# A change to a kernel

A Trainium2 kernel in raw Bass. Each change is traced through the code before it is run; then its result is given, and at the end why.

## The inputs

From the reference program:

~~~python
D_MODEL = 1024
BATCH = 1
SEQ = 512
DEPTH = 2
GRID_W = 64
NUM_MIXERS = 2
HEAD_DIM = 64
MIX_WIDTH = D_MODEL
A_HEADS = MIX_WIDTH // HEAD_DIM
A_WIN_ROWS = 8
A_WIN_COLS = 16
B_Q_HEADS = MIX_WIDTH // HEAD_DIM
B_KV_HEADS = 4
B_QBLK = 128
ROPE_THETA = 10000.0
ROPE_SECTION = HEAD_DIM // 2
PLE_DIM = 256
NORM_EPS = 1e-6
DEPTH_2 = 1
NSA_HEADS = 8
NSA_KV = 2
NSA_REP = NSA_HEADS // NSA_KV
RWKV_HEADS = 8
NSA_WIDTH = NSA_HEADS * HEAD_DIM
RWKV_WIDTH = RWKV_HEADS * HEAD_DIM
MIX_WIDTH_2 = NSA_WIDTH + RWKV_WIDTH
KV_WIDTH = NSA_KV * HEAD_DIM
ROPE_DIM = HEAD_DIM // 4
ROPE_THETA_2 = 500000.0
CMP_BLOCK = 32
CMP_STRIDE = 16
CMP_HIDDEN = 256
SEL_BLOCK = 64
SEL_TOPK = 8
WINDOW = 512
Q_BLOCK = 128
DECAY_RANK = 64
ICLR_RANK = 64
RWKV_SHIFT_WIDTH = 3 * RWKV_WIDTH + DECAY_RANK + ICLR_RANK
IN_SIZES = (NSA_WIDTH, KV_WIDTH, KV_WIDTH, KV_WIDTH, KV_WIDTH, KV_WIDTH, KV_WIDTH,
            3 * NSA_HEADS, NSA_WIDTH, RWKV_SHIFT_WIDTH, RWKV_WIDTH)
RMS_EPS = 1e-6
def setup_inputs(seed=0):
    out = dict(first_inputs(seed))
    for name, value in second_inputs(seed + 1).items():
        if name != "x":
            out[name + "_2"] = value
    return out
def setup_inputs(seed=0):
    import zlib
    import numpy as np
    out = dict(_drawn_inputs(seed))
    spreads = {}
    factors = {'norm_g': 5.456,
     'a_rpb': 6.865,
     'b_q_norm': 8.0,
     'b_k_norm': 8.0,
     'ple_norm_g': 12.869,
     'cmp_pos_k_2': 8.0,
     'cmp_w1_k_2': 3.064,
     'cmp_w2_k_2': 2.768,
     'cmp_pos_v_2': 5.071,
     'decay_up_2': 8.0,
     'k_k_2': 21.249,
     'gn_w_2': 2.815,
     'gn_b_2': 7.459}
    for name, (base, spread) in spreads.items():
        noise = np.random.default_rng([zlib.crc32(name.encode()), seed]).standard_normal(out[name].shape)
        drawn = base * np.exp(spread * noise) if base else spread * noise
        out[name] = __import__('jax').numpy.asarray(drawn.astype(out[name].dtype))
    for name, factor in factors.items():
        out[name] = (out[name] * factor).astype(out[name].dtype)
    return out
~~~

## The kernel

This version passes the check below. Parts that the changes do not touch are left out, as marked.

~~~python
import math
from contextlib import ExitStack
import numpy as np
import concourse.bass as bass
from concourse import mybir
F32 = mybir.dt.float32
F32R = mybir.dt.float32r
BF16 = mybir.dt.bfloat16
I32 = mybir.dt.int32
ALU = mybir.AluOpType
ACT = mybir.ActivationFunctionType
X = mybir.AxisListType.X
P = 128
D = 1024
T = 512
NT = T // P
KB = D // P
# ... lines 18 to 30 left out
    parts, at, n = [], {}, 0
# ... lines 32 to 34 left out
        at[name] = (n, a.shape[1])
# ... lines 36 to 75 left out
def program(nc, A, out):
    ctx = ExitStack()
    with ctx:
# ... lines 79 to 90 left out
        hT = sb2("hT", [P, KB, T], (0, KB * T))
# ... lines 92 to 95 left out
        stat = sb("stat", [P, 640])
# ... lines 97 to 102 left out
        bank = [ctx.enter_context(nc.psum_tensor(f"bank{b}", [P, 512], F32)) for b in range(NBANK)]
        x_kept = nc.dram_tensor("x_kept", [NT, P, D], F32, kind="Internal").ap()
        scratch = nc.dram_tensor("rpb_rows", [16, 1024], F32, kind="Internal").ap()
        def C(name):
            o, n = CAT[name]
            return cst[:, o:o + n]
        def ap(base, dims, off=0):
            return bass.AP(base.tensor, base.offset + off, [list(base.ap[0])] + [list(d) for d in dims])
# ... lines 111 to 113 left out
        ident = C("ident")
# ... lines 115 to 133 left out
        halves, HI, splits = [], {}, []
# ... lines 135 to 197 left out
        filled = sem("filled")
# ... lines 199 to 219 left out
        def S(name):
            if name not in made:
                made[name] = sem(name)
            return made[name]
        order, slot, J, who, nth, count = [], {}, {}, {}, {}, {"a": 0, "v": 0}
        def take(eng, key):
            eng.wait_ge(filled, J[key] + 1)
            return bank[slot[key]]
        given = {"a": 0, "v": 0}
        def give(ins, key):
            given[who[key]] += 1
            assert nth[key] == given[who[key]], (key, nth[key], given)
            ins.then_inc(drained[who[key]], 1)
        def evacuated(eng, key):
            eng.wait_ge(drained[who[key]], nth[key])
        qT = area(0, 4096).rearrange("p (j t) -> p j t", j=8)
        kT = area(4096, 4096).rearrange("p (j t) -> p j t", j=8)
        va = area(8192, 4096).rearrange("p (i n) -> p i n", i=NT)
# ... lines 238 to 240 left out
        ptA = area(16384, 4096).rearrange("p (b e h d) -> p b e h d", b=2, e=2, h=2)
        pA = area(21504, 4096).rearrange("p (b d) -> p b d", b=8)
        ext = area(25600, 1024).rearrange("p (b d) -> p b d", b=2)
        bias = [area(20480, 512), area(20992, 512), area(26624, 512), area(27136, 512)]
# ... lines 245 to 247 left out
        hTf = hT[:, :, :].rearrange("p k t -> p (k t)")
# ... lines 249 to 310 left out
        AR = hT[:, :, :].rearrange("p (j i) t -> p (j i t)", j=4).rearrange("p (j i a t) -> p j i a t", j=4, i=4, a=2)
# ... lines 312 to 325 left out
        mixB = hT[:, :, :].rearrange("p (j h) t -> p j h t", h=2)[:, :, 0, :]
        PC = stat[:, 544:576].rearrange("p (j c) -> p j c", j=4)
# ... lines 328 to 340 left out
        def _(pe):
            def begin(key, consumer, apart=False):
                n = len(order)
                if n >= NBANK:
                    evacuated(pe, order[n - NBANK])
                order.append(key)
                if not apart:
                    opened.append(key)
                slot[key], who[key] = n % NBANK, consumer
                return bank[slot[key]]
            opened = []
            def end(ins, key=None):
                key = key or opened.pop(0)
                J[key] = len(J)
                count[who[key]] += 1
                nth[key] = count[who[key]]
                ins.then_inc(filled, 1)
            def mm(o, l, r, start, stop):
                return nc.tensor.matmul(o, l, r, start=start, stop=stop)
            def need(name):
                n = HI[name]
                pe.wait_ge(raw_loaded[n % NRAW], 16 * (n // NRAW + 1))
            def turn_half(tag, i, hf, src):
                b = begin((tag, i, hf), "v")
                for q in range(4):
                    o = (4 * hf + q) * P
                    ins = nc.tensor.transpose(b[:, q * P:(q + 1) * P], src[:, o:o + P], ident)
# ... lines 368 to 372 left out
            def need3(name):
                pe.wait_ge(s_wlo, splits.index(HI[name]) + 1)
            def used3(name):
                half_last[HI[name]] = len(J) - 1
            def three(o, left, right, start, stop):
                mm(o, left[0], right[0], start, False)
                mm(o, left[0], right[1], False, False)
                return mm(o, left[1], right[0], False, stop)
# ... lines 381 to 416 left out
            def out_proj(tag, l):
# ... lines 418 to 420 left out
                for n in range(4):
# ... lines 422 to 430 left out
                    if n == 0:
                        pe.wait_ge(s_p[l], 16 * NT)
                        for k in range(2):
                            b = begin(("pT", l, k), "v")
                            for i in range(NT):
                                ins = nc.tensor.transpose(b[:, i * P:(i + 1) * P], p_tm[:, i, k * P:(k + 1) * P], ident)
# ... lines 437 to 461 left out
            end(nc.tensor.transpose(b[:, 0:P], vrow[:, :], ident))
# ... lines 463 to 482 left out
            def scoresA(j):
                for hf in range(2):
                    b = [begin(("AS", 4 * j + 2 * hf + e), "v") for e in range(2)]
                    last = [None, None]
                    for m in range(2):
                        t = 2 * hf + m
                        for e in range(2):
                            q, k = qT[64 * e:64 * e + 64, j, :], kT[64 * e:64 * e + 64, j, :]
                            l = q[:, P * t:P * t + P]
                            r = k[:, P * t:P * t + 256] if t < 3 else ap(k, [(384, 2), (1, P)])
                            last[e] = mm(b[e][:, m * 256:(m + 1) * 256], l, r, True, True)
                    for ins in last:
                        end(ins)
# ... lines 496 to 522 stand in the diff
                if j < 8:
                    scoresA(j)
# ... lines 525 to 530 stand in the diff
            act = act3("norm1")
            for n in range(10):
                need3(("B", n))
                if n == 0:
                    head("norm1", lambda i, ready: tm3(("B", 0, i), "a", W3(("B", 0)), i, 0, act, ready=ready))
                elif n < 6:
                    for i in range(NT):
                        tm3(("B", n, i), "a", W3(("B", n)), i, 0, act)
                else:
                    for s in range(2):
                        fm3(("B", n, s), "v", ("B", n), s * P, act)
                used3(("B", n))
            for i in range(NT):
                pe.wait_ge(S("B_rope"), i + 1)
                pe.wait_ge(S("B_rope_k"), i + 1)
                for hf in range(2):
                    b = begin(("BqT", i, hf), "a")
                    for q in range(4):
                        o = (4 * hf + q) * P
                        ins = nc.tensor.transpose(b[:, q * P:(q + 1) * P], qB[:, i, o:o + P], ident)
                    end(ins)
                b = begin(("BkT", i), "a")
                for g in range(4):
                    ins = nc.tensor.transpose(b[:, g * P:(g + 1) * P], kD[:, i, g * P:(g + 1) * P], ident)
                end(ins)
            evacuated(pe, ("BkT", NT - 1))
            def scoresB(s):
                for m in range(4):
                    j, i, e = s // 2, 2 * (s % 2) + m // 2, 64 * (m % 2)
                    b = begin(("BS", 4 * s + m), "a")
                    end(mm(b[:, :], qT[e:e + 64, j, i * P:(i + 1) * P], kTB[e:e + 64, j // 2, :], True, True))
            def transB(s):
                for m in range(4):
# ... lines 564 to 566 left out
                    for k in range(4):
                        ins = nc.tensor.transpose(b[:, k * P:(k + 1) * P], pB[u % 8][:, k * P:(k + 1) * P], ident)
                    end(ins)
            def pvB(s):
# ... lines 571 to 573 left out
                for k in range(4):
                    for e in range(2):
                        ins = mm(b[64 * e:64 * e + 64, 0:256], vB[:, k, g * 64:g * 64 + 64], ptB[:, s % 2, e, k, :],
# ... lines 577 to 612 left out
            for n, name in enumerate(("W1K", "W1V")):
# ... lines 614 to 617 left out
                for ii in range(16):
                    ins = mm(b[0:64, 0:256], fl[:, n, ii * 64:ii * 64 + 64], W((name, ii // 8))[:, ii % 8, :],
# ... lines 620 to 623 left out
                if n == 0:
                    evacuated(pe, "bg")
                    b = begin("bgT", "a")
                    for i in range(NT):
                        ins = nc.tensor.transpose(b[:, i * 24:i * 24 + 24], thC[0:24, 0, i * P:(i + 1) * P],
                                                  ident[0:24, 0:24])
                    end(ins)
            pe.wait_ge(S("C_rope"), 4)
            for i in range(NT):
                for name, src in (("qp", q2), ("qr", q2r)):
                    b = begin((name, i), "a")
                    for j in range(4):
                        ins = nc.tensor.transpose(b[:, j * P:(j + 1) * P], src[:, i, j * P:(j + 1) * P], ident)
                    end(ins)
                b = begin(("kz", i), "a")
                for m in range(4):
                    ins = nc.tensor.transpose(b[:, m * P:(m + 1) * P], kd[:, i, m // 2, (m % 2) * P:(m % 2) * P + P], ident)
# ... lines 641 to 643 left out
            for m in range(4):
                ins = nc.tensor.transpose(b[:, m * 64:m * 64 + 64], hid_t[:, m // 2, (m % 2) * P:(m % 2) * P + P],
                                          ident[0:64, 0:64])
            end(ins)
            def scores_c(i):
                b = begin(("cs", i), "v")
                for h in range(8):
                    ins = mm(b[:, h * 32:h * 32 + 32], qTp[:, h // 2, i * P:(i + 1) * P], kcz[:, h // 4, h % 2, :],
                             True, True)
                end(ins)
            def trans_c(i):
                pe.wait_ge(S("C_pc"), i + 1)
                b = begin(("ct", i), "a")
                for g in range(2):
                    ins = nc.tensor.transpose(b[:, g * P:(g + 1) * P], smC[:, i % 2, g * P:(g + 1) * P], ident)
# ... lines 659 to 669 left out
            for blk in range(2):
                ins = mm(b[0:64, 0:64], w2[:, 0, blk, :], hid[:, 0, blk * 64:blk * 64 + 64], blk == 0, blk == 1)
            end(ins)
            b = begin("vcmp", "v")
            for g in range(2):
                for blk in range(2):
                    ins = mm(b[0:32, g * 64:g * 64 + 64], hid[:, 1, blk * 64 + g * 32:blk * 64 + g * 32 + 32],
# ... lines 677 to 691 left out
            def scoresN(s):
                bs = []
                for m in range(4):
                    j, i, brs, e = cell(s, m)
                    n, nb, es = (i + 1) * P, len(brs), slice(64 * e, 64 * e + 64)
                    b = begin(("NS", 4 * s + m), "a")
                    k = ap(kz[es, brs[0], j // 2, e, :], [(2048, nb), (1, n)])
                    mm(b[:, 0:nb * n].rearrange("p (b n) -> p b n", b=nb), qTr[es, j, i * P:(i + 1) * P], k, True, False)
                    bs.append(b)
                for m, b in enumerate(bs):
                    j, i, brs, e = cell(s, m)
                    nb = len(brs)
                    end(mm(ap(b[:, :], [((i + 1) * P, nb), (1, P)], i * P), identb[:, :],
                           ap(causalb[:, :], [(0, nb), (1, P)]), False, True))
            def transN(s):
                for m in range(4):
# ... lines 708 to 711 left out
                    for k in range(len(brs) * (i + 1)):
                        ins = nc.tensor.transpose(b[:, k * P:(k + 1) * P], pN[u % 8][:, k * P:(k + 1) * P], ident)
                    end(ins)
            def pvN(s):
# ... lines 716 to 720 left out
                for e in range(2):
                    mm(b[64 * e:64 * e + 64, 0:w], vcz[:, g, (2 * j + e) % 4, :], pTc[:, g, t0:t0 + w], True, False)
                for c in range(2):
                    _, i, brs, _ = cell(s, 2 * c)
                    o = i * P - t0
                    for q in range(len(brs) * (i + 1)):
                        br, k = brs[q // (i + 1)], q % (i + 1)
                        for e in range(2):
                            ins = mm(b[64 * e:64 * e + 64, o:o + P], vS[:, k, br, g * 64:g * 64 + 64],
# ... lines 730 to 748 left out
            def head_sums(key, src):
                b = begin(key, "v")
                for i in range(NT):
                    for j in range(4):
                        c = (4 * i + j) * 2
                        ins = mm(b[:, c:c + 2], src[:, j, i * P:(i + 1) * P], C("heads"), True, True)
                end(ins)
            def spread(key, j):
                b = begin((key, j), "v")
                for i in range(NT):
                    o = (4 * i + j) * P
                    ins = nc.tensor.transpose(b[:, i * P:(i + 1) * P], bx[:, o:o + P], ident)
# ... lines 761 to 763 left out
            for j in range(4):
                b = begin(("W", j), "a")
                end(mm(b[:, :], wa[0:64, j * P:(j + 1) * P], wdad[0:64, :], True, True))
            for j in range(4):
                b = begin(("A_", j), "a")
                end(mm(b[:, :], wa[64:128, j * P:(j + 1) * P], wdad[64:128, :], True, True))
# ... lines 770 to 879 left out
            def state_outputs(i):
                b = begin(("Y2", i), "v")
                for c in range(2):
                    for h in range(8):
                        e, j = 64 * (h % 2), h // 2
                        o = j * P + 64 * c
                        ins = mm(b[e:e + 64, o:o + 64], Sst[e:e + 64, (2 * i + c) % 4, j * 64:j * 64 + 64],
                                 RHO[e:e + 64, j, 64 * c:64 * c + 64], True, True)
                end(ins)
            def token_major(i):
                ti = slice(i * P, (i + 1) * P)
                for n, src in enumerate((lambda j: AR[:, j, i, 0, :], lambda j: aF[:, j, ti], lambda j: iP[:, j, ti],
                                         lambda j: vF[:, j, ti])):
                    b = begin(("tm", i, n), "a")
                    for j in range(4):
                        ins = nc.tensor.transpose(b[:, j * P:(j + 1) * P], src(j), ident)
                    end(ins)
            def values(i):
                evacuated(pe, ("tm", i, 3))
                evacuated(pe, ("gr", i, 1, 1))
                b = begin(("X", i), "a")
                for h in range(8):
                    for cs in halves_c:
                        ins = mm(b[cs, h * CH:h * CH + CH], BX[cs, i % 2, h, 2, :], vtm[cs, h * 64:h * 64 + 64], True, True)
                end(ins)
            def turned(i):
                evacuated(pe, ("Q4", i))
                b = begin(("QT", i), "a")
                for h in range(8):
                    for cs in halves_c:
                        ins = mm(b[cs, h * CH:h * CH + CH], Qb[cs, h, :], C("ident64")[cs, :], True, True)
                end(ins)
            co = {}
            def out_part(half, n, i, pieces=4):
# ... lines 914 to 922 left out
                for k in range(k0, k0 + pieces):
                    ins = mm(b[:, :], src[:, k, i * P:(i + 1) * P], w[:, k, :], k == 0, k == 3)
# ... lines 925 to 927 left out
            def mean_job(i):
                evacuated(pe, ("Y2", i))
                b = begin(("gm", i), "v")
                end(mm(b[:, :].rearrange("p (j t) -> p j t", j=4), C("headmean"), yF[:, :, i * P:(i + 1) * P], True, True))
            def square_job(i):
                pe.wait_ge(S("R_gsq"), i + 1)
                b = begin(("gs", i), "v")
                for j in range(4):
                    ins = mm(b[:, 2 * j:2 * j + 2], sqg[:, j * P:(j + 1) * P], C("heads"), True, True)
                end(ins)
            def spread_job(i):
                pe.wait_ge(S("R_gx"), i + 1)
                b = begin(("gb", i), "v")
                for j in range(4):
                    ins = nc.tensor.transpose(b[:, j * P:(j + 1) * P], bxg[:, j * P:(j + 1) * P], ident)
# ... lines 943 to 948 left out
            values(0)
# ... lines 950 to 974 left out
            for i in range(1, NT):
# ... lines 976 to 985 left out
                values(i)
# ... lines 987 to 1033 left out
        def _(act):
# ... lines 1035 to 1042 left out
            def copy(o, i, scale=1.0):
                return nc.scalar.activation(o, i, ACT.Copy, scale=scale)
            nsq = [0]
            def square(tag, i, col, junk=junk):
# ... lines 1047 to 1049 left out
                nc.scalar.activation(junk, x[:, i, :], ACT.Square, accum_out=stat[:, col + i:col + i + 1])\
# ... lines 1051 to 1058 left out
            def high(upto):
                while split[0] < len(splits) and splits[split[0]] <= upto:
                    n = splits[split[0]]
                    act.wait_ge(raw_loaded[n % NRAW], 16 * (n // NRAW + 1))
                    if split[0] >= NHI:
                        act.wait_ge(filled, half_last[splits[split[0] - NHI]] + 1)
# ... lines 1065 to 1083 left out
            def high_pair(j):
                nc.scalar.activation(rounded(o_high[:, T * j:T * j + T]), hT[:, j, :], ACT.Copy)\
# ... lines 1086 to 1098 left out
            def drain_v(n, i):
                key = ("Av", n, i)
                b = take(act, key)
                give(copy(va[:, i, 256 * (n - 8):256 * (n - 7)], b[:, 0:256]), key)
# ... lines 1103 to 1108 left out
            for n in AORD[1:]:
                high(HI[("A", n)] + 1)
# ... lines 1111 to 1123 left out
                else:
                    for s in range(2):
                        k = 2 * (n - 12) + s
                        b = take(act, ("A", n, s))
                        if k >= 2:
                            act.wait_ge(drained["v"], nth[("A", 12 + (k - 2) // 2, (k - 2) % 2)])
                        nc.scalar.activation(th[:, k % 2, :], b[:, :], ACT.Tanh, scale=0.5).then_inc(S("A_tanh"), 1)
            high(HI[("AO", 1)])
            def expA(j):
                for u in range(4 * j, 4 * j + 4):
                    evacuated(act, ("AS", u))
                    act.wait_ge(S("A_min"), u + 1)
# ... lines 1136 to 1145 stand in the diff
                        act.wait_ge(filled, J[("AO_", j - 2)] + 1)
                    give(copy(ptA[:, j % 2, u % 2, (u % 4) // 2, :], b[:, :]), key)
            def high_out(j):
                evacuated(act, ("AO_", j))
                high_pair(j)
            for j in range(8 + 2):
                if j < 8:
                    expA(j)
                if 1 <= j < 9:
# ... lines 1155 to 1159 left out
            def ple(l, tag, col, after):
# ... lines 1161 to 1165 left out
                for n in (1, 2, 3):
                    high(HI[(tag, n)] + 1)
# ... lines 1168 to 1172 left out
                def drain(n, i):
# ... lines 1174 to 1178 left out
                    give(nc.scalar.activation(thp[:, u % 4, :], b[:, 0:256], ACT.Tanh, scale=0.5), key)
                head(f"ple{l}", HI[("PG", l, 0)], lambda i: drain(0, i))
                for n in (1, 2, 3):
                    high(HI[("PG", l, n)] + 1)
# ... lines 1183 to 1194 left out
            ple(0, "AO", 4, square1)
# ... lines 1196 to 1207 left out
            head("norm1", HI[("B", 0)], lambda i: drain_B(0, i))
            for n in range(1, 10):
                high(HI[("B", n)] + 1)
# ... lines 1211 to 1213 left out
                else:
                    for s in range(2):
# ... lines 1216 to 1219 left out
                        nc.scalar.activation(th[:, k % 2, :], b[:, :], ACT.Tanh, scale=0.5).then_inc(S("B_tanh"), 1)
            high(HI[("BO", 1)])
# ... lines 1222 to 1229 left out
            for s in range(16 + 2):
                if s < 16:
                    for u in range(4 * s, 4 * s + 4):
# ... lines 1233 to 1235 left out
                        if u >= 8:
                            act.wait_ge(filled, J[("BT", u - 8)] + 1)
                        c = 128 + u % 8
                        give(nc.scalar.activation(pB[u % 8], b[:, :], ACT.Exp, bias=stat[:, c:c + 1],
                                                  accum_out=stat[:, c + 8:c + 9]), key)
                if 1 <= s < 17:
                    for m in range(4):
                        key = ("BT", 4 * (s - 1) + m)
                        b = take(act, key)
                        if s >= 3:
                            act.wait_ge(filled, J[("BO_", s - 3)] + 1)
# ... lines 1247 to 1265 left out
            for i in range(NT):
                nc.scalar.activation(x[:, i, :], x[:, i, :], ACT.Copy, scale=stat[:, 32 + i:33 + i])\
                  .then_inc(S("x_fin"), 1)
            def tanhs(keys, name, first=0):
                for k, key in enumerate(keys, first):
# ... lines 1271 to 1273 left out
                    nc.scalar.activation(thC[:, k % 2, :], b[:, :], ACT.Tanh, scale=0.5).then_inc(S(name), 1)
# ... lines 1275 to 1277 left out
            high(HI["Csel"])
# ... lines 1279 to 1283 left out
            high(HI[("Cq", 0)])
            keys_values(0, "sel")
            for n in range(2):
                high(HI[("Cq", n)] + 1)
# ... lines 1288 to 1292 left out
            high(HI["Cbg"])
            keys_values(1, "win")
            b = take(act, "bg")
            give(nc.scalar.activation(thC[0:24, 0, :], b[0:24, :], ACT.Tanh, scale=0.5), "bg")
            for n in range(2):
                b = take(act, ("hid", n))
                nc.scalar.activation(thh[:, n, :], b[0:64, 0:256], ACT.Tanh, scale=0.5).then_inc(S("C_thh"), 1)
# ... lines 1300 to 1302 left out
            high(HI[("Cog", 0)])
            act.wait_ge(S("C_clear"), 3)
            for i in range(NT):
# ... lines 1306 to 1311 left out
                for e in range(2):
                    es = slice(64 * e, 64 * e + 64)
# ... lines 1314 to 1317 left out
            high(HI[("Cog", 1)])
            def exp_c(i):
                act.wait_ge(S("C_cs"), i + 1)
                nc.scalar.activation(smC[:, i % 2, :], smC[:, i % 2, :], ACT.Exp).then_inc(S("C_ce"), 1)
# ... lines 1322 to 1336 left out
            high(HI[("R", 2)])
            for s in range(NSTEP + 1):
                if s < NSTEP:
                    for m in range(4):
# ... lines 1341 to 1346 left out
                        if u >= 8:
                            act.wait_ge(filled, J[("NT", u - 8)] + 1)
                        for q in range(len(brs)):
                            c = 584 + 2 * (u % 8) + q
                            ins = nc.scalar.activation(pN[u % 8][:, q * n:q * n + n], b[:, q * n:q * n + n], ACT.Exp,
                                                       bias=stat[:, c:c + 1], accum_out=stat[:, c + 16:c + 17])
                        give(ins, key)
                if s >= 1:
                    for m in range(4):
# ... lines 1356 to 1359 left out
                        if s >= 3:
                            act.wait_ge(filled, J[("NO", s - 3)] + 1)
# ... lines 1362 to 1364 left out
            def fetch(ss):
                for s in ss:
# ... lines 1367 to 1369 left out
                    if s % 2 == 0:
                        high(HI[("R", s // 2)] + 1)
# ... lines 1372 to 1379 left out
            for j in range(4):
                key = ("W", j)
                b = take(act, key)
                give(nc.scalar.activation(lw[:, j, :], b[:, :], ACT.Tanh, bias=stat[:, 576 + j:577 + j], scale=0.5), key)
            for j in range(4):
                key = ("A_", j)
                b = take(act, key)
                give(nc.scalar.activation(aF[:, j, :], b[:, :], ACT.Tanh, bias=stat[:, 580 + j:581 + j], scale=0.5), key)
# ... lines 1388 to 1392 left out
            for j in range(4):
                act.wait_ge(S("R_cum"), j + 1)
                nc.scalar.activation(iP[:, j, :], cum[:, j, :], ACT.Exp, scale=-1.0).then_inc(S("R_P"), 1)
                nc.scalar.activation(lw[:, j, :], lw[:, j, :], ACT.Exp).then_inc(S("R_P"), 1)
                nc.scalar.activation(cum[:, j, :], cum[:, j, :], ACT.Exp).then_inc(S("R_P"), 1)
            fetch([2, 3, 8, 9, 10, 11])
            high(HI[("Rg", 1)])
# ... lines 1400 to 1454 left out
        def _(dve):
            chain = [0]
            def link(ins):
                chain[0] += 1
                ins.then_inc(s_v, 1)
                dve.wait_ge(s_v, chain[0])
            TT, TS, STT = nc.vector.tensor_tensor, nc.vector.tensor_scalar, nc.vector.scalar_tensor_tensor
            def rsqrt(y, v, t):
                link(TS(y.bitcast(I32), v.bitcast(I32), 1, None, ALU.arith_shift_right))
                link(TS(y.bitcast(I32), y.bitcast(I32), -1.0, RSQRT_MAGIC, ALU.mult, ALU.add))
                for _ in range(3):
                    link(STT(t, y, -0.5, y, ALU.mult, ALU.mult))
                    link(TT(t, t, v, ALU.mult))
                    link(STT(y, t, 1.5, y, ALU.add, ALU.mult))
            def rstd_tile(tag, col, i):
                dve.wait_ge(S("ss_" + tag), i + 1)
                v, y = stat[:, col + i:col + i + 1], stat[:, 32 + i:33 + i]
                t, h = stat[:, 36 + i:37 + i], stat[:, 40 + i:41 + i]
                TS(h, v, -0.5 / D, -0.5 * EPS, ALU.mult, ALU.add).then_inc(S("half_variance"), 1)
                halves_made[0] += 1
                link(TS(v, v, 1.0 / D, EPS, ALU.mult, ALU.add))
                link(TS(y.bitcast(I32), v.bitcast(I32), 1, None, ALU.arith_shift_right))
                link(TS(y.bitcast(I32), y.bitcast(I32), -1.0, RSQRT_MAGIC, ALU.mult, ALU.add))
                dve.wait_ge(S("half_variance"), halves_made[0])
                for _ in range(3):
                    link(TS(t, y, h, y, ALU.mult, ALU.mult))
                    link(TS(y, t, 1.5, y, ALU.add, ALU.mult))
                return y
            halves_made = [0]
            def scale_tile(tag, col, i):
                y = rstd_tile(tag, col, i)
                if i >= 2:
                    dve.wait_ge(filled, J[(tag, i - 2, 1)] + 1)
# ... lines 1488 to 1535 left out
            def gates(keys, name, dst):
                for k, key in enumerate(keys):
# ... lines 1538 to 1543 left out
            nc.vector.tensor_copy(identb[:, :], ident).then_inc(S("bf16_constants"), 1)
            nc.vector.tensor_copy(causalb[:, :], C("causal")).then_inc(S("bf16_constants"), 1)
            dve.wait_ge(S("bias_edge"), 4)
            def frontA(j):
                for u in range(4 * j, 4 * j + 4):
                    hf, h = (u % 4) // 2, 2 * j + u % 2
                    key = ("AS", u)
                    dve.wait_ge(s_bias, 3 * h + 3)
                    b = take(dve, key)
                    if j >= 2:
                        dve.wait_ge(filled, J[("AT", u - 8)] + 1)
                    c = 64 + 2 * (u % 8)
                    def lowest(m, w):
                        return nc.vector.tensor_tensor_reduce(
                            pA[:, u % 8, 256 * m:256 * m + 256], b[:, 256 * m:256 * m + 256], w, -1.0, 3.0e38,
# ... lines 1559 to 1577 stand in the diff
                key = (tag, n, i)
                b = take(dve, key)
                xs = x[:, i, w * n:w * n + w]
                give(TT(xs, xs, b[:, 0:w], ALU.add), key)
                evacuated(dve, key)
            def ple(l, tag, col, after):
                for i in range(NT):
                    add_proj(tag, 0, i, 256)
                for k in range(2):
# ... lines 1587 to 1614 left out
            ple(0, "AO", 4, lambda last: norm_after("norm1", 8, last))
# ... lines 1616 to 1632 left out
            ssq = stat[:, 160:240].rearrange("p (i h) -> p i h", i=NT)
# ... lines 1634 to 1641 left out
            link(TS(stat[:, 160:240], stat[:, 160:240], 1.0 / HD, EPS, ALU.mult, ALU.add))
            rsqrt(stat[:, 240:320], stat[:, 160:240], stat[:, 320:400])
            evacuated(dve, ("B", 4, 3))
            def rope(src, nh, col, tabs, i, a, b, last):
                v = ap(src, [(64, nh), (1, 64)])
                link(TT(v, v, ap(stat[:, col:col + nh], [(1, nh), (0, 64)]), ALU.mult))
# ... lines 1648 to 1672 left out
            def outB(s):
                key = ("BO_", s)
                ts = slice(256 * (s % 2), 256 * (s % 2) + 256)
                b = take(dve, key)
                give(STT(hT[:, s // 2, ts], b[:, 0:256], 0.5, G[:, s // 2, ts], ALU.mult, ALU.mult), key)
            for s in range(16):
                if s >= 3:
                    outB(s - 3)
                for u in range(4 * s, 4 * s + 4):
# ... lines 1682 to 1684 left out
                    nc.vector.tensor_reduce(stat[:, 128 + u % 8:129 + u % 8], b[:, :], X, ALU.max, negate=True)\
                        .then_inc(S("B_max"), 1)
                for m in range(0, 4, 2):
# ... lines 1688 to 1690 left out
                    link(nc.vector.reciprocal(stat[:, c + 8:c + 10], stat[:, c:c + 2]))
                    for v in (u, u + 1):
                        c = 144 + v % 8
                        TS(pB[v % 8], pB[v % 8], stat[:, c:c + 1], None, ALU.mult).then_inc(S("B_probs"), 1)
            for s in (13, 14, 15):
                outB(s)
            def final_norm(last):
# ... lines 1698 to 1703 left out
                v, y, t = stat[:, 16:20], stat[:, 32:36], stat[:, 36:40]
                link(TS(v, v, 1.0 / D, EPS, ALU.mult, ALU.add))
# ... lines 1706 to 1708 left out
                v2, y2 = stat[:, 20:24], stat[:, 44:48]
                link(TT(v2, v2, y, ALU.mult))
                link(TT(v2, v2, y, ALU.mult))
                link(TS(v2, v2, 1.0 / D, EPS, ALU.mult, ALU.add))
                rsqrt(y2, v2, stat[:, 48:52])
# ... lines 1714 to 1750 left out
            def gatesC(keys, name, dst, first=0):
                for k, key in enumerate(keys, first):
# ... lines 1753 to 1756 left out
            for n, (src, dst) in enumerate(((q2, q2r), (kd, kd))):
# ... lines 1758 to 1760 left out
                def tabs(name):
                    return ap(C(name), [(8, NT), (0, 8), (1, 8)])
# ... lines 1763 to 1772 left out
            link(TS(gt[:, :, :], gt[:, :, :], 0.5, 0.5, ALU.mult, ALU.add))
# ... lines 1774 to 1800 left out
            def softmax_c(i):
                if i >= 2:
                    dve.wait_ge(filled, J[("ct", i - 2)] + 1)
# ... lines 1804 to 1806 left out
                give(TT(s, b[:, 0:256].rearrange("p (h c) -> p h c", h=8),
                        ap(C("cmpneg"), [(0, 8), (1, 32)], 32 * i), ALU.add), key)
                evacuated(dve, key)
                mx, sm, sc = stat[:, 416:424], stat[:, 424:432], stat[:, 432:440]
                link(nc.vector.tensor_reduce(mx, s, X, ALU.max))
                TT(s, s, ap(mx, [(1, 8), (0, 32)]), ALU.subtract).then_inc(S("C_cs"), 1)
                dve.wait_ge(S("C_ce"), i + 1)
                link(nc.vector.tensor_reduce(sm, s, X, ALU.add))
                link(nc.vector.reciprocal(sm, sm))
                link(TT(sc, sm, ap(gt[:, i, :], [(3, 8)]), ALU.mult))
                link(TT(s, s, ap(C("cmpok"), [(0, 8), (1, 32)], 32 * i), ALU.mult))
# ... lines 1818 to 1862 left out
            TS(stat[:, 576:584], vec[:, V0["w0"]:V0["w0"] + 8], 0.5, None, ALU.mult).then_inc(S("R_half"), 1)
# ... lines 1864 to 1887 left out
            give(TS(stat[:, 448:480], b[:, 0:32], 1e-24, None, ALU.max), "ks")
            evacuated(dve, "ks")
            rsqrt(stat[:, 480:512], stat[:, 448:480], stat[:, 512:544])
            bx3 = bx.rearrange("p (s d) -> p s d", d=64)
            nc.vector.tensor_copy(bx3, ap(stat[:, 480:512], [(1, 32), (0, 64)])).then_inc(S("R_kx"), 1)
# ... lines 1893 to 1900 left out
            for j in range(4):
                link(TT(aF[:, j, :], aF[:, j, :], kk[:, j, :], ALU.mult))
# ... lines 1903 to 1915 left out
            for j in range(4):
# ... lines 1917 to 1920 left out
                else:
                    dve.wait_ge(filled, J[("rg", 3)] + 1)
# ... lines 1923 to 1951 left out
            def spread_of(i):
                key = ("gs", i)
                b = take(dve, key)
                give(TS(stat[:, 448:456], b[:, 0:8], 1.0 / HD, GN_EPS, ALU.mult, ALU.add), key)
                evacuated(dve, key)
                rsqrt(stat[:, 480:488], stat[:, 448:456], stat[:, 512:520])
                nc.vector.tensor_copy(bxg.rearrange("p (s d) -> p s d", d=64), ap(stat[:, 480:488], [(1, 8), (0, 64)]))\
                    .then_inc(S("R_gx"), 1)
            def finish(i):
# ... lines 1961 to 1966 left out
                for j in range(4):
                    ts = slice(i * P, (i + 1) * P)
# ... lines 1969 to 1973 left out
            def gate(i):
                dve.wait_ge(S("R_y"), 4 * i + 4)
                ts = slice(i * P, (i + 1) * P)
                STT(mixB[:, :, ts], yF[:, :, ts], 0.5, Gr[:, :, ts], ALU.mult, ALU.mult).then_inc(S("R_done"), 1)
            def masks(i):
                for jj in range(2):
                    for e in range(2):
# ... lines 1981 to 1983 left out
                        TT(ap(AE[:, h0, :], [(256, 2), (CH, 2), (1, CH)]), ap(b[:, :], [(256, 2), (0, 2), (1, CH)]),
                           ap(C("a16e16"), [(0, 2), (CH, 2), (1, CH)]), ALU.mult).then_inc(S("R_gram"), 1)
                        give(TT(ap(BX[:, i % 2, h0, 1, :], [(512, 2), (1, 3 * CH)]), ap(b[:, :], [(256, 2), (1, 3 * CH)], CH),
                                ap(C("gram"), [(0, 2), (1, 3 * CH)]), ALU.mult), key)
                for e in range(2):
                    key = ("gd", i, e)
                    b = take(dve, key)
                    give(TT(ap(mD[:, e, :], [(2 * CH, 4), (1, CH)]), b[:, 0:256].rearrange("p (j t) -> p j t", j=4),
                            ap(C("a16t"), [(0, 4), (1, CH)]), ALU.mult), key)
                dve.wait_ge(S("R_gram"), 4 * i + 4)
                TT(Qa[:, :, :], mA, ap(C("ident64"), [(0, 8), (1, CH)]), ALU.add).then_inc(S("R_q1"), 1)
            def maps(i):
                for c in range(2):
# ... lines 1997 to 1999 left out
                    TT(MT[:, c, :, :], b[:, :, 0:CH], ap(C("ident64"), [(0, 4), (1, CH)]), ALU.add)
# ... lines 2001 to 2081 left out
        def _(pool):
# ... lines 2083 to 2089 left out
            def lower(n0, n1=None):
                for n in range(n0, (n0 if n1 is None else n1) + 1):
                    if n in splits:
                        pool.wait_ge(s_whi, splits.index(n) + 1)
                        m = halves[n][1][0] * halves[n][1][1]
                        r = raw_slot(n)[:, 0:m]
                        nc.gpsimd.tensor_tensor(rounded(r), r, read_back(high_slot(n)[:, 0:m]), ALU.subtract)\
                            .then_inc(s_wlo, 1)
# ... lines 2098 to 2106 left out
            def low_pair(l, j):
                pool.wait_ge(S("o_high"), 8 * l + j + 1)
                nc.gpsimd.tensor_tensor(rounded(hT[:, j, :]), hT[:, j, :], read_back(o_high[:, T * j:T * j + T]), ALU.subtract)\
# ... lines 2110 to 2115 left out
            lower(0)
# ... lines 2117 to 2122 left out
            lower(1)
# ... lines 2124 to 2126 left out
            pool.dma_start(wa[64:128, :], A["iclr_up_2"][0]).then_inc(s_small, 16)
            pool.wait_ge(S("squares_done"), NT)
            for i in range(4):
                nc.gpsimd.memset(bias[i][0:64, 256:384], NEG).then_inc(S("bias_edge"), 1)
            pool.wait_ge(s_scr, 16)
            load_bias(0)
            load_bias(1)
            lower(2, HI[("A", 12)])
            pool.wait_ge(s_cst, 16)
# ... lines 2136 to 2142 stand in the diff
                o = bias[h % 4]
                def rev(lo, hi, jj):
                    return ap(ext[lo:hi, h % 2, :], [(-1, 32), (-64, 8)], 511 - jj)
                def jk(v, c):
                    return v[:, c:c + 256].rearrange("p (j k) -> p j k", k=8)
                nc.gpsimd.tensor_tensor(jk(o, 0), rev(0, 128, 8), jk(mask, 0), ALU.add).then_inc(s_bias, 1)
                pool.wait_ge(s_bias, 3 * h + 1)
                nc.gpsimd.tensor_tensor(o[0:64, 384:512].rearrange("p (j k) -> p j k", k=8),
                                        ap(ext[0:64, h % 2, :], [(-1, 16), (-64, 8)], 511 - 8),
# ... lines 2152 to 2160 left out
            for l in range(2):
                for j in range(2 if l == 0 else 0, 7):
                    low_pair(l, j)
                evacuated(pool, ("AO_", 7) if l == 0 else ("BO_", 15))
# ... lines 2165 to 2176 left out
                a = HI[("AO" if l == 0 else "BO", 2)]
                lower(a, HI[("PG", l, 0)])
                low_tiles(f"ple{l}")
                if l == 0:
                    lower(HI[("PG", 0, 1)], HI[("B", 0)])
                    low_tiles("norm1")
                    lower(HI[("B", 1)], HI[("BO", 1)])
                else:
                    lower(HI[("PG", 1, 1)], HI["Ckv"])
                    for hf, i in ((0, 0), (0, 3), (1, 0)):
                        low_half("norm2", i, hf, 4 * hf + i + 1)
                    lower(HI["Csel"])
            nc.gpsimd.memset(kcz[:, :, :, :], 0.0).then_inc(S("C_clear"), 1)
            nc.gpsimd.memset(vcz[:, :, :, :], 0.0).then_inc(S("C_clear"), 1)
            lower(HI[("Cq", 0)])
            nc.gpsimd.memset(kz[:, :, :, :, :], 0.0).then_inc(S("C_clear"), 1)
            lower(HI[("Cq", 1)], HI[("R", 2)])
            for m, s in enumerate(RORD):
                if s % 2 == 0 and s != 12:
                    lower(HI[("R", s // 2)] + 1)
# ... lines 2197 to 2201 left out
            lower(HI[("Rg", 1)])
# ... lines 2203 to 2205 left out
        def _(sp):
# ... lines 2207 to 2209 left out
            for n, (src, (k, m)) in enumerate(halves):
# ... lines 2211 to 2213 left out
                if n >= NRAW:
                    sp.wait_ge(filled, half_last[n - NRAW] + 1)
                dst = raw_slot(n)[:, 0:k * m].rearrange("p (k m) -> p k m", k=k)
                sp.dma_start(dst, src).then_inc(raw_loaded[n % NRAW], 16)
                if n == HI[("Cq", 1)]:
# ... lines 2219 to 2221 left out
                for l, tag in enumerate(("AO", "BO")):
                    if n == HI[(tag, 3)]:
# ... lines 2224 to 2226 left out
            sp.wait_ge(filled, half_last[HI[("Rg", 1)]] + 1)
# ... lines 2228 to 2257 left out
~~~

## The check

Each version is built for the chip and then run in the instruction-level simulator with its race detector on. The run must end, and the outputs must be finite and agree with the reference within bounds. A version can fail by a data race, a semaphore race, a deadlock, NaN or inf, wrong values, a read of memory that it has not written, or a refusal by the build. The simulator fills memory that was never written with NaN and refuses most reads of bytes that still belong to an earlier tile.

## Change 1, to the kernel above

~~~diff
--- before.py
+++ after.py
@@ -496,27 +496,35 @@
             def transA(j):
                 for u in range(4 * j, 4 * j + 4):
                     pe.wait_ge(S("A_exp"), u + 1)
-                    b = begin(("AT", u), "a")
+                    b = begin(("AT", u), "v" if u % 4 == 3 else "a")
                     for o in range(0, 4 * P, P):
                         ins = nc.tensor.transpose(b[:, o:o + P], pA[:, u % 8, o:o + P], ident)
                     end(ins)
             def pvA(j):
                 evacuated(pe, ("AT", 4 * j + 3))
-                for name in ("AZ", "AO_"):
-                    b = begin((name, j), "v")
-                    def keys(kt, h):
-                        return va[:, kt, h * 64:h * 64 + 64] if name == "AO_" else C("ones64")
-                    for t in range(3):
-                        for c in range(2):
-                            o = (2 * (t % 2) + c) * P
-                            for e in range(2):
-                                mm(b[64 * e:64 * e + 64, 64 + t * P:64 + (t + 1) * P], keys(t + c, 2 * j + e),
-                                   ptA[:, j % 2, e, t // 2, o:o + P], c == 0, c == 1)
-                    for kt, q, o in ((3, 448, 3 * P), (0, 0, 2 * P + 64)):
+                evacuated(pe, ("AT", 4 * j + 2))
+                b = begin(("AO_", j), "v")
+                def values(kt, h):
+                    return va[:, kt, h * 64:h * 64 + 64]
+                for t in range(3):
+                    for c in range(2):
+                        o = (2 * (t % 2) + c) * P
                         for e in range(2):
-                            ins = mm(b[64 * e:64 * e + 64, q:q + 64], keys(kt, 2 * j + e), ptA[:, j % 2, e, 1, o:o + 64],
-                                     True, True)
-                    end(ins)
+                            mm(b[64 * e:64 * e + 64, 64 + t * P:64 + (t + 1) * P], values(t + c, 2 * j + e),
+                               ptA[:, j % 2, e, t // 2, o:o + P], c == 0, c == 1)
+                for kt, q, o in ((3, 448, 3 * P), (0, 0, 2 * P + 64)):
+                    for e in range(2):
+                        ins = mm(b[64 * e:64 * e + 64, q:q + 64], values(kt, 2 * j + e), ptA[:, j % 2, e, 1, o:o + 64],
+                                 True, True)
+                end(ins)
+            def spreadA(j):
+                pe.wait_ge(S("A_spread"), j + 1)
+                b = begin(("AZ", j), "v")
+                for t in range(3):
+                    nc.tensor.transpose(b[:, 64 + t * P:64 + (t + 1) * P], hT[:, j, t * P:(t + 1) * P], ident)
+                for q, rows_ in ((448, slice(0, 64)), (0, slice(64, P))):
+                    ins = nc.tensor.transpose(b[:, q:q + 64], hT[rows_, j, 3 * P:], ident[rows_, rows_])
+                end(ins)
             evacuated(pe, ("A", 7, 1))
             evacuated(pe, ("Av", 11, 3))
             for j in range(8 + 2):
@@ -525,6 +533,7 @@
                 if 1 <= j < 9:
                     transA(j - 1)
                 if j >= 2:
+                    spreadA(j - 2)
                     pvA(j - 2)
             out_proj("AO", 0)
             ple(0, "norm1")
@@ -1136,10 +1145,12 @@
                     for m in range(2):
                         c = 64 + 2 * (u % 8) + m
                         p = pA[:, u % 8, 256 * m:256 * m + 256]
-                        ins = nc.scalar.activation(p, p, ACT.Exp, bias=stat[:, c:c + 1], scale=-1.0)
+                        s = 80 + 8 * (j % 2) + 2 * (2 * (u % 4 // 2) + m) + u % 2
+                        ins = nc.scalar.activation(p, p, ACT.Exp, bias=stat[:, c:c + 1], scale=-1.0,
+                                                   accum_out=stat[:, s:s + 1])
                     ins.then_inc(S("A_exp"), 1)
             def ptA_copy(j):
-                for u in range(4 * j, 4 * j + 4):
+                for u in range(4 * j, 4 * j + 3):
                     key = ("AT", u)
                     b = take(act, key)
                     if j >= 2:
@@ -1559,19 +1570,34 @@
                             ALU.add, ALU.min, stat[:, c + m:c + m + 1])
                     lowest(0, bias[h % 4][:, 0:256]).then_inc(S("A_min"), 1)
                     give(lowest(1, bias[h % 4][:, 256 * hf:256 * hf + 256]), key)
+            def sumsA(j):
+                dve.wait_ge(S("A_exp"), 4 * j + 4)
+                s = stat[:, 80 + 8 * (j % 2):88 + 8 * (j % 2)]
+                r = stat[:, 96 + 8 * (j % 2):104 + 8 * (j % 2)]
+                link(nc.vector.reciprocal(r, s))
+                nc.vector.tensor_copy(hT[:, j, :].rearrange("p (s d) -> p s d", d=64), ap(r, [(1, 8), (0, 64)]))\
+                    .then_inc(S("A_spread"), 1)
+            def last_copyA(j):
+                key = ("AT", 4 * j + 3)
+                b = take(dve, key)
+                if j >= 2:
+                    dve.wait_ge(filled, J[("AO_", j - 2)] + 1)
+                give(nc.vector.tensor_copy(ptA[:, j % 2, 1, 1, :], b[:, :]), key)
             def outA(j):
                 key = ("AZ", j)
                 b = take(dve, key)
                 g, o = G[:, j, :], hT[:, j, :]
-                give(nc.vector.reciprocal(o, b[:, :]), key)
+                give(TT(g, g, b[:, :], ALU.mult), key)
                 evacuated(dve, key)
-                link(TT(g, g, o, ALU.mult))
                 key = ("AO_", j)
                 b = take(dve, key)
                 give(STT(o, b[:, :], 0.5, g, ALU.mult, ALU.mult), key)
             for j in range(8 + 2):
                 if j < 8:
                     frontA(j)
+                if 1 <= j < 9:
+                    sumsA(j - 1)
+                    last_copyA(j - 1)
                 if j >= 2:
                     outA(j - 2)
             def add_proj(tag, n, i, w):
@@ -2136,7 +2162,9 @@
             mask = C("nbr")
             for h in range(16):
                 if h == 2:
-                    lower(HI[("A", 12)] + 1, HI[("AO", 1)])
+                    lower(HI[("A", 12)] + 1, HI[("A", 15)])
+                if h in (8, 12):
+                    lower(HI[("AO", h // 4 - 2)])
                 pool.wait_ge(s_ext[h % 2], 16 * (h // 2 + 1))
                 if h >= 4:
                     evacuated(pool, ("AS", 4 * (h // 2 - 2) + 2 + h % 2))
~~~

### Trace

1. The hunks, in order.
 - PE `transA`: the fourth `("AT", u)` of each j goes to consumer "v".
 - PE `pvA`: the ones-matmul into the AZ bank goes, and a second `evacuated` appears. `spreadA` fills the AZ bank by transposing `hT[:, j, :]`, after semaphore `A_spread`.
 - PE loop: `spreadA(j - 2)` runs before `pvA(j - 2)`.
 - ACT `expA`: `accum_out` into `stat` columns 80..95. `ptA_copy` covers three u instead of four.
 - DVE: new `sumsA` (stat 96..111, `hT[:, j]`) and `last_copyA`; `outA` multiplies by the AZ bank.
 - Pool: the lowering of AO 0 and AO 1 moves to h = 8 and h = 12.

2. Do the "v" counts still match `assert nth[key] == given[who[key]]`? On PE, a middle trip j = 4 ends AS 16..19 (v), AT 12, 13, 14 (a), AT 15 (v), AZ 2 (v), AO_ 2 (v). On DVE, trip 4 gives AS 16..19, then `last_copyA(3)` gives AT 15, then `outA(2)` gives AZ 2 and AO_ 2. At j = 0 only AS appears on both. At j = 9 PE ends AZ 7 and AO_ 7, and DVE gives the same two. ACT gives three AT per j, as PE ends three "a" keys. The orders agree.

3. Can the bank ring block? The number of banks is not printed; with the chip's eight, trip j takes ten entries. AT 2 and AT 3 of j-1 reuse the banks of AZ and AO_ of j-3, which DVE drained in its trip j-1. AT 1 reuses AT 3 of j-2, drained by `last_copyA(j-2)` in trip j-1. AZ of j-2 reuses AS 0 of j, drained in `frontA(j)`, which precedes everything else of that trip on DVE. `spreadA(j-2)` needs `A_spread >= j-1`, posted by `sumsA(j-2)` in DVE trip j-1. `last_copyA(j-1)` needs AT 3 of j-1, which PE issues before `spreadA(j-2)`. No cycle is formed.

4. Is `ptA` ordered between its writers and readers? `last_copyA` writes `ptA[:, j % 2, 1, 1, :]`, and u % 4 = 3 means e = 1, h = 1, the same place as before. For j >= 2 it waits for `J[("AO_", j - 2)] + 1`, so the earlier reader is done. `pvA` waits on both AT 4j+3 (drained v) and AT 4j+2 (drained a); the latter also covers u = 0 and 1. Both consumers are covered.

5. Are the sums stored where they are read? Slot `s` is 80 + 8(j%2) + 2t + e with t = 2(u%4//2) + m. For j = 0: u = 0, m = 0 gives 80; u = 3, m = 1 gives 87. For j = 7: 88..95. Minima occupy 64..79, so there is no overlap with them. `sumsA` waits `A_exp >= 4j + 4`. The rewrite of slot j%2 by `expA(j)` waits for AS 4j to be evacuated, and that give follows the linked reciprocal of `sumsA(j-2)` on DVE. Column 128t + 64e + d of `hT[:, j]` holds the reciprocal of block t, head e. Transposed, it lands on partition 64e + d, column 64 + 128t + row, matching AO_.

6. Does the sum over 256 keys equal the old AZ for t = 3? The old code took rows 0..63 with the chunk at 3P and rows 64..127 with the chunk at 2P only. Now both chunks are summed, so the unused one must be exp'd to zero. For rows 0..63 the memset of `bias[i][0:64, 256:384]` to NEG does that. The lines that fill rows 64..127, columns 384..511 are left out, so no fault can be built there.

7. Is `hT[:, j]` free when `sumsA` writes it? Its A projections precede `scoresA` on PE, and the skill says MATMULs complete in program order, so the AS fill behind `A_exp` covers them. `outA` rewrites it only after AZ has filled, hence after the transposes read it. `evacuated(dve, key)` orders the product into `g` before the STT reads it. One PSUM operand per VectorE instruction is legal.

8. Does Pool still lower everything in time? h = 8 lowers AO 0 and h = 12 lowers AO 1; ACT issues `high(HI[("AO", 1)])` before `expA`, and PE needs the low halves only in `out_proj`. Whether an index stands between A 15 and AO 0 is left out. Nothing shown opposes it.

9. Are the five transposes of `spreadA` legal together? The first three use all 128 rows. The last two come from `for q, rows_ in ((448, slice(0, 64)), (0, slice(64, P)))`: the first reads `hT[0:64, ...]` with `ident[0:64, 0:64]`, the second `hT[64:128, ...]` with `ident[64:128, 64:128]`. Each outputs [128, 64], on all four quadrants of one bank, at columns 448..511 and 0..63. Their inputs start at partitions 0 and 64, so the row tiles are (0) and (64), in the same tiling mode.

10. Can those two be in flight together? They are adjacent on PE, with no wait between. The Trainium skill's TensorE page says tiles with different row groups overlap, starting about 4 ns apart. Its PSUM page says two TensorE writes from different row tiles of one tiling mode into one bank and quadrant raise a collision, disjoint columns notwithstanding; software must keep them apart. In-order completion does not separate streams that overlap.

11. Does a nearby form show the same pattern as harmless? `scoresA` also uses row groups 0 and 64, but with one bank per e. `scoresB` and `scoresN` open a bank per m. `state_outputs`, `values` and `turned` put row half e on output partitions of the same half, so quadrants differ. `scores_c` shares a bank only through full-height `kcz`. None of them sends two row tiles to the same quadrants of one bank back to back, so the new pair is alone, and it recurs for all eight j.

12. Weighing. Counts, bank reuse, the sums' slots and the moved `hT` write close on printed lines. The open fault is the pair of half-height transposes into one AZ bank, on every schedule from j = 0. The values would otherwise be right, so the expected first failure is a PSUM bank conflict between two unordered PE writes; the remaining doubt is whether the check follows row tiles of TensorE.

Verdict before the run: it fails with a data race (chance of passing: 42 in 100).

### Result

The version failed with a data race.

~~~text
PsumBankConflict: PSUM bank conflict (core 0): PE WRITE(bank5) and the earlier PE WRITE(bank5) both use PSUM bank 5, partitions 0-31, and nothing orders them: the earlier instruction is PE instruction #1053 and engine PE is only synchronized with PE instructions through #1028. PSUM collision: two Tensor Engine matmuls from different row tiles (stationary operands at SBUF partitions 0 and 64, tiling mode 64x128) write the same PSUM bank quadrant (partitions 0-127 and 0-127) without ordering. The PE array runs different row tiles of one tiling mode concurrently; on trn2 this is NRT error 1004 (PSUM_COLLISION) at 4 or more fp32 columns per matmul and silently wrong sums at 1-2 columns.
Prior Instruction I-1213 :  PE Matmult out=[dt.float32@bank5_set+448:[[512, 128], [1, 64]]] in=[dt.float32@cst_set:[[2754, 64], [1, 64]], dt.float32@hT_set+384:[[4096, 64], [1, 128]]] start_tensor_calc=True stop_tensor_calc=True is_transpose=True tile_size=(64, 128) tile_position=(0, 0) 
Current Instruction I-1214 :  PE Matmult out=[dt.float32@bank5_set:[[512, 128], [1, 64]]] in=[dt.float32@cst_set+176320:[[2754, 64], [1, 64]], dt.float32@hT_set+262528:[[4096, 64], [1, 128]]] start_tensor_calc=True stop_tensor_calc=True is_transpose=True tile_size=(64, 128) tile_position=(64, 0)  update:S[filled]++1
~~~

## Trying a fix

Step 10 found this. Prior I-1213 is the `q = 448` transpose, stationary `hT` at partition 0, I-1214 the `q = 0` one at 64; both write bank5. Full-height matmuls against halves of `ident` supply one row tile; step 11's other printed places need no mending.

~~~diff
--- before.py
+++ after.py
@@ -523,6 +523,6 @@
                 for t in range(3):
                     nc.tensor.transpose(b[:, 64 + t * P:64 + (t + 1) * P], hT[:, j, t * P:(t + 1) * P], ident)
-                for q, rows_ in ((448, slice(0, 64)), (0, slice(64, P))):
-                    ins = nc.tensor.transpose(b[:, q:q + 64], hT[rows_, j, 3 * P:], ident[rows_, rows_])
+                for q, o in ((448, 0), (0, 64)):
+                    ins = mm(b[:, q:q + 64], hT[:, j, 3 * P:], ident[:, o:o + 64], True, True)
                 end(ins)
             evacuated(pe, ("A", 7, 1))
~~~

Both stationary operands now span partitions 0 to 127, so no second row tile meets the bank. Output column n takes row n or 64 + n of `hT`, as before; nothing accumulates, and counts, banks and space stay. The product with zeros needs finite reciprocals everywhere. The moved lowering and the left-out mask fill for rows 64 to 127 are the remaining risks, both likely sound. Chance of passing: 81 in 100.

The patched version passed the check.

The check passes, so row-tile order, values and the moved lowering hold together in the simulator; the patched version was not run on a chip. The patch cures the fault: both writes now come from one full-height row tile, with no wait added. It gives up only the transpose form of the two half-height transposes, which become full-height matmuls; the sums from `accum_out` and `spreadA` stay. The forecast's words on the mask fill and on the moved lowering rested on left-out lines.

## Why change 1 failed

The rule is in the message and on the Trainium skill's PSUM page: different row tiles of one tiling mode run concurrently, so software must order their writes into one bank and quadrant. Before the change the AZ bank was filled by matmuls over full-height `C("ones64")` and `ptA`; their outputs differed in column tile, never in row tile.

On a chip. The pair would do harm: each instruction writes 64 columns, beyond the 4 named, and both sources give error 1004.

The trace in hindsight. The verdict, a data race, was right, though the chance of passing stood at 42 in 100. Steps 9 and 10 decided it, and both hold. The failure message settles the closing doubt of step 12 about row tiles.

Step 3 assumed eight banks, since `NBANK` is not printed. Step 6 (rows 64..127 of the bias), step 7 (where the A projections stand), step 8 (indices between A 15 and AO 0) and step 11 (`halves_c`) rested partly on left-out lines. So step 12 goes too far where it says that bank reuse and the moved `hT` write "close on printed lines". The column in step 5, 64 + 128t + row, is false for t = 3 and rows 64 to 127: they land in columns 0 to 63, as `q = 0` shows. The patched version changes nothing but the two half-height transposes, so in the simulator its pass settles the doubts of steps 6 and 8.

To carry over. When a change splits a TensorE transpose or matmul into operands starting at different SBUF partitions, list the row tile, bank and output quadrants of each neighbouring instruction. Within one bank and quadrant, disjoint columns do not separate two row tiles of one tiling mode.
